# A change to a kernel

A Trainium2 kernel in Tile. Each change is traced through the code before it is run; then its result is given, and at the end why.

## The inputs

From the reference program:

~~~python
D_MODEL = 1024
BATCH = 1
SEQ = 256
DEPTH = 2
N_MIXERS = 4
PLE_DIM = 256
ALPHA = (2 * DEPTH) ** 0.25
BETA = (8 * DEPTH) ** -0.25
LN_EPS = 1e-5
RMS_EPS = 1e-6
FOX_HEADS = 16
FOX_HEAD_DIM = D_MODEL // FOX_HEADS
Q_BLOCK = 128
LRU_WIDTH = 1280
LRU_BLOCKS = 10
LRU_BLOCK_DIM = LRU_WIDTH // LRU_BLOCKS
LRU_CONV = 4
LRU_C = 8.0
CONF_KERNEL = 31
GDN_HEADS = 8
GDN_HEAD_DIM = D_MODEL // GDN_HEADS
GDN_CONV = 4
GDN_CHUNK = 64
D_FF = 2816
N_EXPERTS = 8
TOP_K = 2
D_EXPERT = 3584
MOE_BLOCK = 256
N_FOX = len(range(0, DEPTH, N_MIXERS))
N_LRU = len(range(1, DEPTH, N_MIXERS))
N_CONV = len(range(2, DEPTH, N_MIXERS))
N_GDN = len(range(3, DEPTH, N_MIXERS))
N_DENSE = len(range(0, DEPTH, 2))
N_MOE = len(range(1, DEPTH, 2))
kernel_name = "hybrid_fox_rglru_conformer_gdn_moe_trunk"
~~~

The reference program's inputs, by name, type and shape:

~~~text
x: float32 [1, 256, 1024]
p: float32 [2, 1, 256, 256]
ln_mix_g: float32 [2, 1024]
ln_mix_b: float32 [2, 1024]
ln_ffn_g: float32 [2, 1024]
ln_ffn_b: float32 [2, 1024]
ple_w: float32 [2, 256, 1024]
ple_gate_w: float32 [2, 1024, 1024]
fox_w_in: float32 [1, 1024, 3088]
fox_b_f: float32 [1, 16]
fox_w_out: float32 [1, 1024, 1024]
lru_w_in: float32 [1, 1024, 2560]
lru_conv_w: float32 [1, 4, 1280]
lru_conv_b: float32 [1, 1280]
lru_w_a: float32 [1, 10, 128, 128]
lru_b_a: float32 [1, 1280]
lru_w_x: float32 [1, 10, 128, 128]
lru_b_x: float32 [1, 1280]
lru_lambda: float32 [1, 1280]
lru_w_out: float32 [1, 1280, 1024]
cv_w_in: float32 [0, 1024, 2048]
cv_b_in: float32 [0, 2048]
cv_dw_w: float32 [0, 31, 1024]
cv_dw_b: float32 [0, 1024]
cv_ln_g: float32 [0, 1024]
cv_ln_b: float32 [0, 1024]
cv_w_out: float32 [0, 1024, 1024]
cv_b_out: float32 [0, 1024]
gdn_w_in: float32 [0, 1024, 4112]
gdn_conv_w: float32 [0, 4, 3072]
gdn_a_log: float32 [0, 8]
gdn_dt_bias: float32 [0, 8]
gdn_norm_g: float32 [0, 128]
gdn_w_out: float32 [0, 1024, 1024]
ffn_w_gu: float32 [1, 1024, 5632]
ffn_w_down: float32 [1, 2816, 1024]
moe_w_router: float32 [1, 1024, 8]
moe_b_router: float32 [1, 8]
moe_w_gu: float32 [1, 8, 1024, 7168]
moe_w_down: float32 [1, 8, 3584, 1024]
~~~

## The kernel

This version passes the check below. Parts that the changes do not touch are left out, as marked.

~~~python
from contextlib import ExitStack
import concourse.bass as bass
import concourse.tile as tile
from concourse import mybir
from concourse._compat import with_exitstack
F32 = mybir.dt.float32
F32R = mybir.dt.float32r
BF16 = mybir.dt.bfloat16
I32 = mybir.dt.int32
U32 = mybir.dt.uint32
AF = mybir.ActivationFunctionType
ALU = mybir.AluOpType
AX = mybir.AxisListType
PSUM = bass.MemoryType.PSUM
P = 128
S = 256
NT = S // P
D = 1024
KD = D // P
ALPHA = 4 ** 0.25
LN_EPS = 1e-5
HEADS = 16
DH = 64
D_FF = 2816
PLE = 256
LRU_W = 1280
LRU_B = LRU_W // P
N_EXP = 8
D_EXP = 3584
# ... lines 30 to 38 stand in the diff
    def __init__(self, nc, pool):
# ... lines 40 to 45 stand in the diff
        i = len(self.raws)
        src, _, loads = self.todo[i]
        if self.pool2 is not None and i % (N_RAW + N_RAW2) >= N_RAW:
            raw = self.pool2.tile(list(src.shape), F32, tag="raw2", name=f"raw{i}", bufs=N_RAW2)
        else:
            raw = self.pool.tile(list(src.shape), F32, tag="raw", name=f"raw{i}", bufs=N_RAW)
        step = src.shape[1] // loads
        for q in range(loads):
            self.nc.sync.dma_start(raw[:, q * step:(q + 1) * step, :], src[:, q * step:(q + 1) * step, :])
        self.raws.append(raw)
    def _split_one(self):
        nc, n = self.nc, len(self.parts)
        i, q = divmod(n, 2)
        raw, (src, lo_engine, _) = self.raws[i], self.todo[i]
        half = src.shape[1] // 2
        shape = [P, half, src.shape[2]]
        hi = self.pool.tile(shape, F32R, tag="whi", name=f"whi{n}", bufs=N_PIECE)
        lo = self.pool.tile(shape, F32R, tag="wlo", name=f"wlo{n}", bufs=N_PIECE)
        piece = raw[:, q * half:(q + 1) * half, :]
        nc.scalar.copy(hi, piece)
        lo_engine.tensor_sub(lo, piece, hi.bitcast(F32))
        self.parts.append((hi, lo))
        if q:
            self.raws[i] = None
# ... lines 70 to 78 stand in the diff
        i = 2 * self.used
        halves = self.parts[i], self.parts[i + 1]
        self.parts[i] = self.parts[i + 1] = None
        half = self.todo[self.used][0].shape[1] // 2
        self.used += 1
        def w(k):
            hi, lo = halves[k // half]
            return hi[:, k % half, :], lo[:, k % half, :]
        return w
@with_exitstack
def hybrid_trunk_kernel(ctx: ExitStack, tc: tile.TileContext, x, p, ln_mix_g, ln_mix_b, ln_ffn_g, ln_ffn_b,
                        ple_w, ple_gate_w, fox_w_in, fox_b_f, fox_w_out, lru_w_in, lru_conv_w, lru_conv_b,
                        lru_w_a, lru_b_a, lru_w_x, lru_b_x, lru_lambda, lru_w_out, ffn_w_gu, ffn_w_down,
                        moe_w_router, moe_b_router, moe_w_gu, moe_w_down, out):
    nc = tc.nc
    V, A, T, G = nc.vector, nc.scalar, nc.tensor, nc.gpsimd
    consts = ctx.enter_context(tc.tile_pool(name="consts", bufs=1))
    keep = ctx.enter_context(tc.tile_pool(name="keep", bufs=1))
    wpool = ctx.enter_context(tc.tile_pool(name="wpool", bufs=1))
    ps = ctx.enter_context(tc.tile_pool(name="ps", bufs=1, space=PSUM))
    dense = ExitStack()
    act = dense.enter_context(tc.tile_pool(name="act", bufs=1))
    uid = [0]
    def nm(s):
        uid[0] += 1
        return f"{s}_{uid[0]}"
    def bank(tag):
        return ps.tile([P, 512], F32, tag=tag, name=nm(tag), bufs={"acc": 4, "mm": 2, "tr": 2}[tag])
    def slab(shape, dt=F32):
        return act.tile(shape, dt, tag="slab", name=nm("slab"), bufs=N_SLAB)
    def x_tile():
        return keep.tile([P, D], F32, tag="x", name=nm("x"), bufs=4)
    HALF = [slice(0, 512), slice(512, 1024)]
    TOK = [slice(0, P), slice(P, 2 * P)]
    ws = Stream(nc, wpool)
# ... lines 114 to 117 left out
    def moe_cols(e, up, j, h):
        c = up * D_EXP + 512 * j
        return moe_w_gu[0, e][512 * h:512 * (h + 1), c:c + 512].rearrange("(k p) n -> p k n", p=P)
    def add_ple(i, lo=None):
        ws.add(rows(ple_w[i], 0), lo)
    def add_gate(i):
        for c in range(4):
            ws.add(cols(ple_gate_w[i], 256 * c))
    for g in range(2):
        for part in range(3):
            for c in range(2):
                ws.add(cols(fox_w_in[0], part * D + g * 512 + c * 256), loads=1 if g + part + c else 2)
    for c in range(4):
        ws.add(rows(fox_w_out[0], 256 * c))
    add_ple(0, G)
    NJ = D_FF // 256
    for j in range(NJ):
        ws.add(cols(ffn_w_gu[0], 256 * j), None if j else G)
        ws.add(cols(ffn_w_gu[0], D_FF + 256 * j))
        if 0 < j < NJ - 1:
            ws.add(rows(ffn_w_down[0], 256 * (j - 1)))
    for j in (NJ - 2, NJ - 1):
        ws.add(rows(ffn_w_down[0], 256 * j))
    add_gate(0)
    for j in range(5):
        ws.add(cols(lru_w_in[0], LRU_W + 256 * j))
    for j in range(5):
        ws.add(cols(lru_w_in[0], 256 * j))
    for j in range(5):
        ws.add(rows(lru_w_out[0], 256 * j))
    LAST = N_EXP * NG
    def new_pair(s):
        return 0 < s < LAST and s % (2 * NG) == 0
    def add_gu(s, up):
        if s < LAST:
            ws.add(moe_cols(s // NG, up, s % NG, 0), None if s + up else G)
            ws.add(moe_cols(s // NG, up, s % NG, 1), None if s + up else G)
    def add_down(s):
        if s:
# ... lines 157 to 162 stand in the diff
            add_down(s)
        else:
# ... lines 165 to 172 stand in the diff
        t = x_tile()
# ... lines 174 to 180 stand in the diff
    G.iota(diff_i, pattern=[[1, P]], base=0, channel_multiplier=-1)
    ident = consts.tile([P, P], F32, name="ident")
    V.tensor_scalar(ident, diff_i, 0.0, None, op0=ALU.is_equal)
    ident_r = consts.tile([P, P], F32R, name="ident_r")
# ... lines 185 to 191 stand in the diff
    V.tensor_scalar(before, diff_i, 0.0, None, op0=ALU.is_gt)
    ones_b = consts.tile([P, P], BF16, name="ones_b")
    V.memset(ones_b, 1.0)
    maskc = consts.tile([P, P], BF16, name="maskc")
    V.tensor_scalar(maskc, diff_i, 0.0, NEG, op0=ALU.is_gt, op1=ALU.mult)
    slot_i = consts.tile([P, P], I32, name="slot_i")
    G.iota(slot_i, pattern=[[1, P]], base=0, channel_multiplier=0)
    slots = consts.tile([P, P], F32, name="slots")
# ... lines 200 to 218 stand in the diff
        T.matmul(o, ll, rh, start=False, stop=last)
    def tok_cols(o, xT, w, tb, k0=0, nk=KD, first=True, last=True):
        for k in range(nk):
# ... lines 222 to 237 stand in the diff
                        first and q == 0 and k == 0, last and q == n_p - 1 and k == 1)
    ln_gb = {}
    def load_ln(key, g, b):
        ts = []
        for v in (g, b):
            t = keep.tile([P, D], F32, tag="lngb", name=nm("lngb"), bufs=2)
            nc.sync.dma_start(t, v.rearrange("(o d) -> o d", o=1).broadcast_to([P, D]))
            ts.append(t)
        ln_gb[key] = ts
    def norm_stats(t, n, st):
        V.bn_stats(st[:, n, :], t[:, HALF[n]])
    def norm_apply(t, st, key):
        g, b = ln_gb[key]
        mv = keep.tile([P, 2], F32, tag="lnmv", name=nm("lnmv"), bufs=2)
# ... lines 252 to 262 stand in the diff
        t, st = x_tile(), new_stats()
# ... lines 264 to 271 stand in the diff
            t = keep.tile([P, PLE], F32, tag="praw", name=nm("praw"), bufs=2)
            nc.sync.dma_start(t, p[i, 0, TOK[tb], :])
            ts.append(t)
        return ts
    def p_transpose(ts):
        b = bank("tr")
        for tb in range(NT):
            for k in range(2):
                T.transpose(b[:, k * S + tb * P:k * S + (tb + 1) * P], ts[tb][:, k * P:(k + 1) * P], ident)
        hi = keep.tile([P, 2, S], F32R, tag="pTh", name=nm("pTh"), bufs=1)
        lo = keep.tile([P, 2, S], F32R, tag="pTl", name=nm("pTl"), bufs=1)
        bv = b.rearrange("p (k t) -> p k t", k=2)
        A.copy(hi, bv)
        V.tensor_sub(lo, bv, hi.bitcast(F32))
        return hi, lo
    def ple_proj(pT, new):
        ph, pl = pT
        w = ws.take()
        r = []
        for tb in range(NT):
            t = new()
            for n in range(2):
                b = bank("mm")
                for k in range(2):
                    hi, lo = w(k)
                    mm3(b, ph[:, k, TOK[tb]], pl[:, k, TOK[tb]], hi[:, HALF[n]], lo[:, HALF[n]], k == 0, k == 1)
# ... lines 298 to 311 stand in the diff
                done(tb, n)
    def log1p_exp_neg(z, shape, name):
        def t_(s):
            return consts.tile(shape, F32, name=f"{name}_{s}")
        e, d, q, q2, s = t_("e"), t_("d"), t_("q"), t_("q2"), t_("s")
        V.scalar_tensor_tensor(e, z, -1.0, z, op0=ALU.mult, op1=ALU.min)
        A.activation(e, e, AF.Exp)
# ... lines 319 to 321 left out
        V.tensor_mul(q2, q, q)
        V.tensor_scalar(s, q2, 2.0 / 15, 2.0 / 13, op0=ALU.mult, op1=ALU.add)
        for c in (11, 9, 7, 5, 3, 1):
            V.tensor_mul(s, s, q2)
            V.tensor_scalar_add(s, s, 2.0 / c)
        V.tensor_mul(s, s, q)
# ... lines 328 to 334 stand in the diff
    V.tensor_sub(wf_l, wf_raw, wf_h.bitcast(F32))
    fps = bank("tr")
# ... lines 337 to 343 stand in the diff
    for tb in range(NT):
        T.transpose(fzv[:, tb, :], fzT[:, TOK[tb]], ident[:HEADS, :HEADS])
    fz = consts.tile([P, NT, HEADS], F32, name="fz")
    V.tensor_copy(fz, fzv)
    l1 = log1p_exp_neg(fz, [P, NT, HEADS], "lf")
    logf = consts.tile([P, NT, HEADS], F32, name="logf")
    V.scalar_tensor_tensor(logf, fz, 0.0, l1, op0=ALU.min, op1=ALU.subtract)
# ... lines 351 to 358 stand in the diff
    ap = att.enter_context(tc.tile_pool(name="att", bufs=1))
    def in_proj(g):
        qk = {"q": [], "k": []}
        for which, crow, src in (("q", 64, cT), ("k", 65, ncT)):
            for c in range(2):
                t = slab([P, 4, S])
                G.memset(t[64:128, :, :], 0.0)
                G.memset(t[64:66, :, :], 1.0)
                h0 = g * 8 + c * 4
                nc.sync.dma_start(t[crow:crow + 1, :, :], src[h0:h0 + 4, :])
                w = ws.take()
                tv = t.rearrange("p (t two) s -> p t two s", two=2)
                b = bank("mm")
                bv = b.rearrange("p (t s) -> p t s", t=2)
                for u in range(2):
                    feat_cols(bv[:, u, :], xT, w, u)
                for two in range(2):
                    src_ps = bv[two * 64:(two + 1) * 64, :, :]
                    if which == "q":
                        A.mul(tv[0:64, :, two, :], src_ps, DH ** -0.5)
                    else:
                        V.tensor_copy(tv[0:64, :, two, :], src_ps)
                qk[which].append(t)
        vt = slab([P, NT, 512])
        w0, w1 = ws.take(), ws.take()
        for tb in range(NT):
            b = bank("mm")
            tok_cols(b[:, 0:256], xT, w0, tb)
            tok_cols(b[:, 256:512], xT, w1, tb)
            A.copy(vt[:, tb, :], b)
        return qk["q"], qk["k"], vt
    def attend(g, qs, ks, vt, oT):
        for tb in range(NT):
            nk = tb + 1
            hp = 4 // nk
            kw = nk * P
# ... lines 395 to 397 left out
            for h0 in range(0, 8, hp):
                if h0 % 4 == 0:
                    obs.append(bank("acc"))
                b = bank("mm")
                bv = b.rearrange("p (h s) -> p h s", h=hp)
                for h in range(hp):
                    hh = h0 + h
                    T.matmul(bv[:, h, :], qs[hh // 4][:, hh % 4, TOK[tb]], ks[hh // 4][:, hh % 4, 0:kw],
                             start=True, stop=False)
                    T.matmul(bv[:, h, kw - P:], ident_b, maskc, start=False, stop=True)
                V.tensor_reduce(nmx[:, h0:h0 + hp], bv, axis=AX.X, op=ALU.max, negate=True)
                pr = ap.tile([P, hp, kw], F32, tag="pr", name=nm("pr"), bufs=3)
                for h in range(hp):
                    A.activation(pr[:, h, :], bv[:, h, :], AF.Exp, bias=nmx[:, h0 + h:h0 + h + 1],
                                 accum_out=ssum[:, h0 + h:h0 + h + 1])
                pb = bank("tr")
                pv = pb.rearrange("p (h k q) -> p h k q", h=hp, k=nk)
                for h in range(hp):
                    for k in range(nk):
                        T.transpose(pv[:, h, k, :], pr[:, h, k * P:(k + 1) * P], ident)
                prT = ap.tile([P, hp, nk, P], F32, tag="prT", name=nm("prT"), bufs=3)
                V.tensor_copy(prT, pv)
                for h in range(hp):
                    hh = h0 + h
                    pair = (hh // 2) * P
                    for k in range(nk):
                        T.matmul(obs[-1][:, (hh % 4) * P:(hh % 4 + 1) * P], prT[:, h, k, :], vt[:, k, pair:pair + P],
# ... lines 425 to 431 stand in the diff
                obv = ob.rearrange("p (a two d) -> p a two d", two=2, d=DH)
                for two in range(2):
                    src = obv.rearrange("p (q w) two d -> p q w two d", w=2)[:, :, two, two, :]
                    V.tensor_mul(ov[:, 2 * q:2 * q + 2, two, :], src,
                                 rv[:, 2 * q:2 * q + 2, two, None].to_broadcast([P, 2, DH]))
            transposed(lambda k: o[:, k * P:(k + 1) * P], tb, oT[g])
    oT = new_xT()
    qkv = in_proj(0)
    p0 = p_load(0)
    load_ln("mix0", ln_mix_g[0], ln_mix_b[0])
    pT = p_transpose(p0)
# ... lines 443 to 445 left out
    att.close()
    def half_parts(yT, c, w):
        hi, lo = yT[c // 2]
        k = 2 * (c % 2)
        return hi[:, k:k + 2, :], lo[:, k:k + 2, :], w
    def accumulators():
        return [[bank("acc") for _ in range(2)] for _ in range(NT)]
    accs = accumulators()
    for c in range(2):
# ... lines 455 to 468 stand in the diff
    chan = consts.tile([80, P], F32, name="chan")
    nc.sync.dma_start(chan[0:40, :], lru_conv_w[0].rearrange("k (c p) -> (k c) p", p=P))
    for n, v in enumerate((lru_conv_b, lru_b_a, lru_b_x, lru_lambda)):
        nc.sync.dma_start(chan[40 + 10 * n:50 + 10 * n, :], v[0].rearrange("(c p) -> c p", p=P))
    wr_raw = consts.tile([P, KD, N_EXP], F32, name="wr_raw")
    nc.sync.dma_start(wr_raw, moe_w_router[0].rearrange("(k p) n -> p k n", p=P))
    br_b = consts.tile([P, N_EXP], F32, name="br_b")
    nc.sync.dma_start(br_b, moe_b_router.broadcast_to([P, N_EXP]))
    wax = []
    for c in range(0, LRU_B, 4):
        n = min(4, LRU_B - c)
        t = slab([P, 2, 4, P])
        for k, w in enumerate((lru_w_a, lru_w_x)):
            nc.sync.dma_start(t[:, k, 0:n, :], w[0][c:c + n].rearrange("n i j -> i n j"))
        wax.append(t)
    ff = ExitStack()
    fp = ff.enter_context(tc.tile_pool(name="ff", bufs=1))
    accs = accumulators()
    def ff_up(j):
        wg, wu = ws.take(), ws.take()
        hh = fp.tile([P, 2, S], F32R, tag="hh", name=nm("hh"), bufs=3)
        hl = fp.tile([P, 2, S], F32R, tag="hl", name=nm("hl"), bufs=3)
        for c in range(2):
# ... lines 492 to 498 stand in the diff
            V.tensor_sub(hl[:, c, :], sl, hh[:, c, :].bitcast(F32))
        return hh, hl
    held = ff_up(0)
    for j in range(1, NJ):
        h_new = ff_up(j)
        if j < NJ - 1:
            part = (*held, ws.take())
            for tb in range(NT):
                row_chunks(accs[tb], [part], tb, j == 1, False)
            held = h_new
    parts = [(*held, ws.take()), (*h_new, ws.take())]
    xT = new_xT()
# ... lines 511 to 517 stand in the diff
    b = bank("tr")
    T.transpose(b[:, 0:80], chan, ident[0:80, 0:80])
    ch = consts.tile([P, 80], F32, name="ch")
    V.tensor_copy(ch, b[:, 0:80])
# ... lines 522 to 528 stand in the diff
    V.tensor_add(sp8, sp8, l1)
    V.tensor_scalar_mul(sp8, sp8, -8.0)
    lru = ExitStack()
    lp = lru.enter_context(tc.tile_pool(name="lru", bufs=1))
    GRP = [range(0, 4), range(4, 8), range(8, 10)]
    def blocks():
        t = [slab([P, 4, S]) for _ in range(3)]
# ... lines 536 to 540 left out
    def gates(c):
        b = bank("tr")
        T.matmul(b[:, 0:S], wax[c // 4][:, 0, c % 4, :], us[c], start=True, stop=True)
        T.matmul(b[:, S:2 * S], wax[c // 4][:, 1, c % 4, :], us[c], start=True, stop=True)
        A.activation(rs_[c], b[:, 0:S], AF.Sigmoid, bias=ch[:, 50 + c:51 + c])
        sig.append(A.activation(is_[c], b[:, S:2 * S], AF.Sigmoid, bias=ch[:, 60 + c:61 + c]))
        G.tensor_mul(is_[c], is_[c], us[c])
# ... lines 548 to 579 stand in the diff
                    u, m = ut[q][:, 0:n, :], rt[q][:, 0:n, :]
# ... lines 581 to 587 stand in the diff
                    n = len(grp)
                    m = rt[q][:, 0:n, :]
                    sq_i = A.activation(m, m, AF.Sqrt)
                    V.tensor_mul(it[q][:, 0:n, :], it[q][:, 0:n, :], m)
# ... lines 592 to 601 stand in the diff
            A.activation(ge, gv, AF.Gelu_apprx_tanh)
        for t in range(2):
# ... lines 604 to 615 stand in the diff
    self32 = persist([P, NT, N_EXP], F32, "self32")
    wt = persist([P, NT, N_EXP], F32, "wt")
    posm = persist([P, NT, N_EXP], F32, "posm")
# ... lines 619 to 625 stand in the diff
                T.transpose(b[:, k * P:(k + 1) * P], x3[tb][:, h * 512 + k * P:h * 512 + (k + 1) * P], ident)
            (V.tensor_copy if h else A.copy)(x3T[:, 4 * h:4 * h + 4, :], b.rearrange("p (k t) -> p k t", k=4))
        def small(s, w=N_EXP, dt=F32):
            return consts.tile([P, w], dt, tag=s, name=nm(s), bufs=2)
        lgT_ps = bank("tr")
        for k in range(KD):
            T.matmul(lgT_ps[0:N_EXP, 0:P], wr_raw[:, k, :], x3T[:, k, :], start=k == 0, stop=k == KD - 1)
        lgT = consts.tile([N_EXP, P], F32, tag="lgT", name=nm("lgT"), bufs=2)
        V.tensor_copy(lgT, lgT_ps[0:N_EXP, 0:P])
        lg_ps = bank("tr")
        T.transpose(lg_ps[:, 0:N_EXP], lgT, ident[0:N_EXP, 0:N_EXP])
# ... lines 637 to 648 left out
        if tb:
            T.matmul(o, ones_b, sel[:, 0, :], start=True, stop=False)
        T.matmul(o, before, sel[:, tb, :], start=tb == 0, stop=True)
        V.scalar_tensor_tensor(posm[:, tb, :], o, 1.0, self32[:, tb, :], op0=ALU.add, op1=ALU.mult)
        V.tensor_scalar_add(posm[:, tb, :], posm[:, tb, :], -1.0)
        def weights():
            w1, w2 = small("w1", 1), small("w2", 1)
            V.tensor_sub(w2, mx[:, 1:2], mx[:, 0:1])
            A.activation(w2, w2, AF.Exp)
            V.tensor_scalar_add(w1, w2, 1.0)
            V.reciprocal(w1, w1)
            V.tensor_mul(w2, w2, w1)
            V.tensor_scalar_mul(s1, s1, w1)
            V.scalar_tensor_tensor(wt[:, tb, :], s2, w2, s1, op0=ALU.mult, op1=ALU.add)
        return weights
    pos_ps = bank("mm")
# ... lines 665 to 676 stand in the diff
        A.copy(x3h[tb], x3[tb])
        (V if tb else G).tensor_sub(x3l[tb], x3[tb], x3h[tb].bitcast(F32))
    def gather(e0):
        oh = []
        for tb in range(NT):
            t = mp.tile([P, 2 * CAP], F32R, tag=f"oh{tb}", name=nm("oh"), bufs=1)
            for e in range(2):
                V.tensor_scalar(t[:, e * CAP:(e + 1) * CAP], slots, posm[:, tb, e0 + e:e0 + e + 1], None,
                                op0=ALU.is_equal)
            oh.append(t)
        xe = [(mp.tile([P, 4, S], F32R, tag="xe", name=nm("xe"), bufs=4),
               mp.tile([P, 4, S], F32R, tag="xe", name=nm("xe"), bufs=4)) for _ in range(2)]
        for d in range(KD):
            b = bank(("tr", "mm")[d % 2])
            for part, src in enumerate((x3h, x3l)):
                for tb in range(NT):
                    T.matmul(b[:, part * S:(part + 1) * S], src[tb][:, d * P:(d + 1) * P], oh[tb],
                             start=tb == 0, stop=tb == NT - 1)
            A.copy(xe[d // 4][0][:, d % 4, :], b[:, 0:S])
            V.tensor_copy(xe[d // 4][1][:, d % 4, :], b[:, S:2 * S])
        ohT = []
        for e in range(2):
            b = bank("tr")
            br = b.bitcast(F32R)
            for tb in range(NT):
                T.transpose(br[:, TOK[tb]], oh[tb][:, e * CAP:(e + 1) * CAP], ident_r)
            t = mp.tile([P, S], F32R, tag="ohT", name=nm("ohT"), bufs=4)
            A.copy(t, b[:, 0:S])
            ohT.append(t)
        return xe, ohT
    def moe_gu_half(o, xe, col, k0):
        tok_cols(o, xe, ws.take(), col, k0, 4, k0 == 0, k0 == 4)
    def moe_h_transpose(h):
        b = bank("tr")
        for k in range(4):
            T.transpose(b[:, k * P:(k + 1) * P], h[:, k * P:(k + 1) * P], ident)
        hT = mp.tile([P, 4, P], F32R, tag="hT", name=nm("hT"), bufs=1)
        hTl = mp.tile([P, 4, P], F32R, tag="hTl", name=nm("hTl"), bufs=1)
        bv = b.rearrange("p (k t) -> p k t", k=4)
        A.copy(hT, bv)
        V.tensor_sub(hTl, bv, hT.bitcast(F32))
        return hT, hTl
    def moe_down(y, hT, hTl, j):
        ch_ = [ws.take()]
        for c in range(2):
            for n in range(2):
                for k in range(2):
                    hi, lo = ch_[c](k)
                    mm3(y[n], hT[:, 2 * c + k, :], hTl[:, 2 * c + k, :], hi[:, HALF[n]], lo[:, HALF[n]],
                        j == 0 and c == 0 and k == 0, j == NG - 1 and c == 1 and k == 1)
# ... lines 727 to 748 stand in the diff
            V.tensor_scalar_add(pz, posm[:, tb, e:e + 1], -float(CAP))
            t = lt.tile([P, CAP], F32R, tag=f"oh{tb}", name=nm("oh"), bufs=1)
            V.tensor_scalar(t, slots, pz, None, op0=ALU.is_equal)
            oh.append(t)
        for d in range(KD):
            b = bank("mm")
            for n, src in enumerate((x3h, x3l)):
                for tb in range(NT):
                    T.matmul(b[:, 0:CAP], src[tb][:, d * P:(d + 1) * P], oh[tb],
                             start=n == 0 and tb == 0, stop=n == 1 and tb == NT - 1)
            V.tensor_copy(xe[:, d * CAP:(d + 1) * CAP], b[:, 0:CAP])
        V.memset(y, 0.0)
        for j in range(NG):
            gu = []
            for up in range(2):
# ... lines 764 to 808 stand in the diff
    for tb in range(NT):
        t = x_tile()
        A.mul(t, x3[tb], ALPHA)
        acc.append(t)
    cnt_ps = pos_ps[0:1, 32:32 + N_EXP]
    for tb in range(NT):
        T.matmul(cnt_ps, ones_b[:, 0:1], sel[:, tb, :], start=tb == 0, stop=tb == NT - 1)
    V.tensor_copy(cnt[:, 0:N_EXP], cnt_ps)
    V.tensor_reduce(cnt[:, N_EXP:N_EXP + 1], cnt_ps, axis=AX.X, op=ALU.max)
    h = hT = y = None
    for s in range(LAST + 1):
        e, j = divmod(s, NG)
        pe, pj = divmod(s - 1, NG)
# ... lines 822 to 824 left out
        if pj == 0:
            y = [bank("acc") for _ in range(2)]
        def down():
            hT = moe_h_transpose(h)
            return hT
        if new_pair(s):
            pairs[e // 2] = gather(e)
            hT = moe_h_transpose(h)
            moe_down(y, *hT, pj)
        if s < LAST:
            xe = pairs[e // 2][0]
            gb = bank("mm")
            moe_gu_half(gb, xe, e % 2, 0)
        if s and not new_pair(s):
            hT = moe_h_transpose(h)
        if s < LAST:
            moe_gu_half(gb, xe, e % 2, 4)
            sl = mp.tile([P, 512], F32, tag="sl", name=nm("sl"), bufs=2)
            A.activation(sl, gb, AF.Silu)
# ... lines 844 to 850 stand in the diff
            moe_gu_half(ub, xe, e % 2, 4)
# ... lines 852 to 860 stand in the diff
        st = new_stats()
        for n in range(2):
            norm_stats(acc[tb], n, st)
        norm_apply(acc[tb], st, "ffn1")
# ... lines 865 to 871 stand in the diff
        "lru_lambda", "lru_w_out", "ffn_w_gu", "ffn_w_down", "moe_w_router", "moe_b_router", "moe_w_gu",
        "moe_w_down"]
_OUTS = [((1, S, D), "float32")]
def kernel(**inputs):
    import numpy as _np
    import concourse.bacc as _bacc
# ... lines 878 to 882 left out
    for name in _INS:
        a = _np.ascontiguousarray(inputs[name])
        arrays[f"in_{name}_dram"] = a
        args.append(nc.dram_tensor(f"in_{name}_dram", a.shape, _mybir.dt.from_np(a.dtype), kind="ExternalInput").ap())
    for i, (shape, dtype) in enumerate(_OUTS):
        dt = _mybir.dt.from_np(_np.dtype(dtype))
        args.append(nc.dram_tensor(f"out_{i}_dram", shape, dt, kind="ExternalOutput").ap())
# ... lines 890 to 894 left out
~~~

## The check

Each version is built for the chip and then run in the instruction-level simulator with its race detector on. The run must end, and the outputs must be finite and agree with the reference within bounds. A version can fail by a data race, a semaphore race, a deadlock, NaN or inf, wrong values, a read of memory that it has not written, or a refusal by the build. The simulator fills memory that was never written with NaN and refuses most reads of bytes that still belong to an earlier tile. Tile gives a tile its slot at its first write; tiles of one tag take their slots in the order in which the code first writes them, while other ready work may be reordered; a deadlock over slots is found when the kernel is built.

## Change 1, to the kernel above

~~~diff
--- before.py
+++ after.py
@@ -30,9 +30,9 @@
 NG = D_EXP // 512
 CAP = 128
 NEG = -1.0e30
-N_RAW = 4
-N_RAW2 = 2
-N_PIECE = 6
+N_RAW = 5
+N_RAW2 = 4
+N_PIECE = 5
 N_SLAB = 16
 LATE_STEP = (N_EXP - 2) * NG + 4
 class Stream:
@@ -40,6 +40,7 @@
         self.nc, self.pool, self.pool2 = nc, pool, None
         self.todo, self.raws, self.parts = [], [], []
         self.used = 0
+        self.limit = None
     def add(self, src, lo=None, loads=1):
         self.todo.append((src, lo or self.nc.vector, loads))
     def _load_one(self):
@@ -70,9 +71,12 @@
     def ahead(self):
         n = len(self.todo)
         ring = N_RAW + (N_RAW2 if self.pool2 is not None else 0)
-        while len(self.raws) < min(n, self.used + N_PIECE // 2 + ring):
+        while len(self.raws) < min(n, self.used + (N_PIECE + 1) // 2 + ring):
             self._load_one()
-        while len(self.parts) < min(2 * n, 2 * self.used + N_PIECE):
+        upto = min(2 * n, 2 * self.used + max(N_PIECE, 2))
+        if self.limit is not None:
+            upto = min(upto, max(self.limit, 2 * self.used + 2))
+        while len(self.parts) < upto:
             self._split_one()
     def take(self):
         self.ahead()
@@ -157,6 +161,7 @@
             e, j = divmod(s - 1, NG)
             ws.add(rows(moe_w_down[0, e], 512 * j))
             ws.add(rows(moe_w_down[0, e], 512 * j + 256))
+    add_ple(1, G)
     for s in range(LAST + 1):
         if not new_pair(s):
             add_gu(s, 0)
@@ -165,8 +170,6 @@
             add_down(s)
             add_gu(s, 0)
         add_gu(s, 1)
-        if s == LAST - 3:
-            add_ple(1)
     add_gate(1)
     xcur = []
     for tb in range(NT):
@@ -174,7 +177,7 @@
         nc.sync.dma_start(t, x[0, TOK[tb], :])
         xcur.append(t)
     wf_raw = consts.tile([P, KD, HEADS], F32, name="wf_raw")
-    A.dma_start(wf_raw, fox_w_in[0][:, 3 * D:].rearrange("(k p) n -> p k n", p=P))
+    nc.sync.dma_start(wf_raw, fox_w_in[0][:, 3 * D:].rearrange("(k p) n -> p k n", p=P))
     bf = consts.tile([HEADS, 1], F32, name="bf")
     A.dma_start(bf, fox_b_f.rearrange("o h -> h o"))
     diff_i = consts.tile([P, P], I32, name="diff_i")
@@ -185,7 +188,9 @@
     V.tensor_scalar(ident_r, diff_i, 0.0, None, op0=ALU.is_equal)
     ident_b = consts.tile([P, P], BF16, name="ident_b")
     V.tensor_scalar(ident_b, diff_i, 0.0, None, op0=ALU.is_equal)
-    triu_ones = consts.tile([P, 2 * P], F32, name="triu_ones")
+    fox = x_tile()
+    triu_ones, fzT, cT, ncT = (fox[:, S * i:S * (i + 1)] for i in range(4))
+    fzT, cT, ncT = fzT[0:HEADS, :], cT[0:HEADS, :], ncT[0:HEADS, :]
     V.memset(triu_ones, 1.0)
     V.tensor_scalar(triu_ones[:, 0:P], diff_i, 0.0, None, op0=ALU.is_ge)
     before = consts.tile([P, P], BF16, name="before")
@@ -200,19 +205,26 @@
     V.tensor_copy(slots, slot_i)
     nhalf = consts.tile([P, 1], F32, name="nhalf")
     G.memset(nhalf, -0.5)
+    def splits_after(*ins):
+        with ExitStack() as st:
+            for i in ins:
+                st.enter_context(tc.issue_after(i.ins))
+            ws.limit = None
+            ws.ahead()
     def transposed(get, tb, dst):
         b = bank("tr")
         for k in range(4):
             T.transpose(b[:, k * P:(k + 1) * P], get(k), ident)
         bv = b.rearrange("p (k t) -> p k t", k=4)
         hi, lo = dst
-        A.copy(hi[:, :, TOK[tb]], bv)
-        V.tensor_sub(lo[:, :, TOK[tb]], bv, hi[:, :, TOK[tb]].bitcast(F32))
+        return (A.copy(hi[:, :, TOK[tb]], bv),
+                V.tensor_sub(lo[:, :, TOK[tb]], bv, hi[:, :, TOK[tb]].bitcast(F32)))
     def new_xT():
         return [(slab([P, 4, S], F32R), slab([P, 4, S], F32R)) for _ in range(2)]
     def x_transpose(xt, tb, dst, half=None):
         for h in range(2) if half is None else (half,):
-            transposed(lambda k: xt[:, h * 512 + k * P:h * 512 + (k + 1) * P], tb, dst[h])
+            ins = transposed(lambda k: xt[:, h * 512 + k * P:h * 512 + (k + 1) * P], tb, dst[h])
+        return ins
     def mm3(o, lh, ll, rh, rl, first, last):
         T.matmul(o, lh, rh, start=first, stop=False)
         T.matmul(o, lh, rl, start=False, stop=False)
@@ -222,16 +234,17 @@
             xh, xl = xT[(k0 + k) // 4]
             kk = (k0 + k) % 4
             mm3(o, xh[:, kk, TOK[tb]], xl[:, kk, TOK[tb]], *w(k), first and k == 0, last and k == nk - 1)
-    def feat_cols(o, xT, w, c):
+    def feat_cols(o, xT, w, c, k0=0, nk=KD, first=True, last=True):
         sl = slice(c * P, (c + 1) * P)
-        for k in range(KD):
+        for k in range(k0, k0 + nk):
             xh, xl = xT[k // 4]
             hi, lo = w(k)
-            mm3(o, hi[:, sl], lo[:, sl], xh[:, k % 4, :], xl[:, k % 4, :], k == 0, k == KD - 1)
+            mm3(o, hi[:, sl], lo[:, sl], xh[:, k % 4, :], xl[:, k % 4, :],
+                first and k == k0, last and k == k0 + nk - 1)
     def row_chunks(accs, parts, tb, first, last):
         n_p = len(parts)
-        for n in range(2):
-            for q, (yh, yl, w) in enumerate(parts):
+        for q, (yh, yl, w) in enumerate(parts):
+            for n in range(2):
                 for k in range(2):
                     hi, lo = w(k)
                     mm3(accs[n], yh[:, k, TOK[tb]], yl[:, k, TOK[tb]], hi[:, HALF[n]], lo[:, HALF[n]],
@@ -252,11 +265,12 @@
         V.bn_aggr(mv, st)
         rstd = keep.tile([P, 1], F32, tag="lnrs", name=nm("lnrs"), bufs=2)
         G.tensor_scalar_add(rstd, mv[:, 1:2], LN_EPS)
-        G.tensor_tensor(rstd, rstd, nhalf, op=ALU.pow)
+        ins = G.tensor_tensor(rstd, rstd, nhalf, op=ALU.pow)
         for ns in HALF:
             V.scalar_tensor_tensor(t[:, ns], t[:, ns], mv[:, 0:1], g[:, ns], op0=ALU.subtract, op1=ALU.mult)
         for ns in HALF:
             V.scalar_tensor_tensor(t[:, ns], t[:, ns], rstd, b[:, ns], op0=ALU.mult, op1=ALU.add)
+        return ins
     def new_stats():
         return keep.tile([P, 2, 6], F32, tag="lnst", name=nm("lnst"), bufs=2)
     def residual_norm(accs, xt, key):
@@ -264,8 +278,7 @@
         for n in range(2):
             V.scalar_tensor_tensor(t[:, HALF[n]], xt[:, HALF[n]], ALPHA, accs[n], op0=ALU.mult, op1=ALU.add)
             norm_stats(t, n, st)
-        norm_apply(t, st, key)
-        return t
+        return t, norm_apply(t, st, key)
     def p_load(i):
         ts = []
         for tb in range(NT):
@@ -298,14 +311,14 @@
                 A.copy(t[:, HALF[n]], b)
             r.append(t)
         return r
-    def ple_gate(xs, xT, ple, done):
+    def ple_gate(xs, xT, ple, new_sg, done):
         for n in range(2):
             w0, w1 = ws.take(), ws.take()
             for tb in range(NT):
                 b = bank("mm")
                 tok_cols(b[:, 0:256], xT, w0, tb)
                 tok_cols(b[:, 256:512], xT, w1, tb)
-                sg = keep.tile([P, 512], F32, tag="sg", name=nm("sg"), bufs=2)
+                sg = new_sg()
                 A.activation(sg, b, AF.Sigmoid)
                 V.tensor_mul(sg, sg, ple[tb][:, HALF[n]])
                 V.tensor_add(xs[tb][:, HALF[n]], xs[tb][:, HALF[n]], sg)
@@ -328,7 +341,8 @@
         return s
     xT = new_xT()
     for tb in range(NT):
-        x_transpose(xcur[tb], tb, xT)
+        ins = x_transpose(xcur[tb], tb, xT)
+    splits_after(*ins)
     wf_h = consts.tile([P, KD, HEADS], F32R, name="wf_h")
     wf_l = consts.tile([P, KD, HEADS], F32R, name="wf_l")
     A.copy(wf_h, wf_raw)
@@ -337,7 +351,6 @@
     for k in range(KD):
         xh, xl = xT[k // 4]
         mm3(fps[:HEADS, 0:S], wf_h[:, k, :], wf_l[:, k, :], xh[:, k % 4, :], xl[:, k % 4, :], k == 0, k == KD - 1)
-    fzT = consts.tile([HEADS, S], F32, name="fzT")
     V.tensor_scalar(fzT, fps[:HEADS, 0:S], bf, None, op0=ALU.add)
     fz_ps = bank("tr")
     fzv = fz_ps[:, 0:NT * HEADS].rearrange("p (t h) -> p t h", t=NT)
@@ -351,8 +364,6 @@
     cb = bank("tr")
     T.matmul(cb[:HEADS, 0:S], logf[:, 0, :], triu_ones, start=True, stop=False)
     T.matmul(cb[:HEADS, P:S], logf[:, 1, :], triu_ones[:, 0:P], start=False, stop=True)
-    cT = consts.tile([HEADS, S], F32, name="cT")
-    ncT = consts.tile([HEADS, S], F32, name="ncT")
     V.tensor_copy(cT, cb[:HEADS, 0:S])
     A.mul(ncT, cb[:HEADS, 0:S], -1.0)
     att = ExitStack()
@@ -425,7 +436,7 @@
                                  start=k == 0, stop=k == nk - 1)
             rs = ap.tile([P, 8], F32, tag="rs", name=nm("rs"), bufs=2)
             V.reciprocal(rs, ssum)
-            o = ap.tile([P, 512], F32, tag="o", name=nm("o"), bufs=2)
+            o = keep.tile([P, 512], F32, tag="yh", name=nm("o"), bufs=2)
             ov = o.rearrange("p (q two d) -> p q two d", two=2, d=DH)
             rv = rs.rearrange("p (q two) -> p q two", two=2)
             for q, ob in enumerate(obs):
@@ -455,14 +466,17 @@
         part = half_parts(oT, c, ws.take())
         for tb in range(NT):
             row_chunks(accs[tb], [part], tb, c == 0, False)
+    ws.limit = 2 * ws.used + 5
     parts = [half_parts(oT, c, ws.take()) for c in (2, 3)]
     xT = new_xT()
     x1 = []
     for tb in range(NT):
         row_chunks(accs[tb], parts, tb, False, True)
-        x1.append(residual_norm(accs[tb], xcur[tb], "mix0"))
+        t, ins = residual_norm(accs[tb], xcur[tb], "mix0")
+        x1.append(t)
         if tb == 0:
             x_transpose(x1[0], 0, xT)
+    splits_after(ins)
     ple = ple_proj(pT, lambda: slab([P, D]))
     x_transpose(x1[1], 1, xT)
     load_ln("ffn0", ln_ffn_g[0], ln_ffn_b[0])
@@ -492,7 +506,7 @@
             b = bank("mm")
             feat_cols(b[:, 0:S], xT, wg, c)
             feat_cols(b[:, S:2 * S], xT, wu, c)
-            sl = fp.tile([P, S], F32, tag="sl", name=nm("sl"), bufs=3)
+            sl = keep.tile([P, S], F32, tag=("yh", "yl")[c], name=nm("sl"), bufs=2)
             A.activation(sl, b[:, 0:S], AF.Silu)
             V.tensor_mul(sl, sl, b[:, S:2 * S])
             A.copy(hh[:, c, :], sl)
@@ -511,7 +525,8 @@
     x2 = []
     for tb in range(NT):
         row_chunks(accs[tb], parts, tb, False, True)
-        x2.append(residual_norm(accs[tb], x1[tb], "ffn0"))
+        t, ins = residual_norm(accs[tb], x1[tb], "ffn0")
+        x2.append(t)
         x_transpose(x2[tb], tb, xT)
     ff.close()
     load_ln("mix1", ln_mix_g[1], ln_mix_b[1])
@@ -522,7 +537,7 @@
     lam = ch[:, 70:80]
     sp8 = consts.tile([P, LRU_B], F32, name="sp8")
     xT3 = new_xT()
-    ple_gate(x2, xT, ple, lambda tb, n: x_transpose(x2[tb], tb, xT3, n))
+    ple_gate(x2, xT, ple, lambda: slab([P, 512]), lambda tb, n: x_transpose(x2[tb], tb, xT3, n))
     xT = xT3
     l1 = log1p_exp_neg(lam, [P, LRU_B], "sp")
     V.tensor_scalar(sp8, lam, -1.0, 0.0, op0=ALU.mult, op1=ALU.max)
@@ -548,32 +563,36 @@
         V.tensor_scalar_mul(rs_[c], rs_[c], sp8[:, c:c + 1])
     for j in range(5):
         w = ws.take()
-        b = bank("mm")
-        bv = b.rearrange("p (t s) -> p t s", t=2)
-        for t in range(2):
-            feat_cols(bv[:, t, :], xT, w, t)
+        if j == 0:
+            bv = [bank("acc")[:, 0:S] for _ in range(2)]
+            for k0 in (0, 4):
+                for t in range(2):
+                    feat_cols(bv[t], xT, w, t, k0, 4, k0 == 0, k0 == 4)
+        else:
+            b = bank("mm")
+            bv = [b[:, 0:S], b[:, S:2 * S]]
+            for t in range(2):
+                feat_cols(bv[t], xT, w, t)
         for t in range(2):
             c = 2 * j + t
             u = us[c]
-            A.activation(u, bv[:, t, :], AF.Identity, bias=ch[:, 40 + c:41 + c], scale=ch[:, 30 + c:31 + c])
+            A.activation(u, bv[t], AF.Identity, bias=ch[:, 40 + c:41 + c], scale=ch[:, 30 + c:31 + c])
             for k in range(3):
                 sh = 3 - k
-                V.scalar_tensor_tensor(u[:, sh:], bv[:, t, 0:S - sh], ch[:, 10 * k + c:10 * k + c + 1], u[:, sh:],
+                V.scalar_tensor_tensor(u[:, sh:], bv[t][:, 0:S - sh], ch[:, 10 * k + c:10 * k + c + 1], u[:, sh:],
                                        op0=ALU.mult, op1=ALU.add)
-        if j > 1:
-            gates(2 * j - 4)
-            gates(2 * j - 3)
+        for c in {2: (0, 1), 3: (2, 3), 4: (4, 5, 6, 7)}.get(j, ()):
+            gates(c)
     gate_ps = []
-    for j, tag in enumerate(("mm", "mm", "tr", "tr", "mm")):
+    for j, tag in enumerate(("acc", "mm", "mm", "tr", "tr")):
         w = ws.take()
         b = bank(tag)
         for t in range(2):
             feat_cols(b[:, t * S:(t + 1) * S], xT, w, t)
         gate_ps.append(b)
-        if j < 2:
-            gates(2 * j + 6)
-            gates(2 * j + 7)
-        if j == 1:
+        if j == 0:
+            gates(8)
+            gates(9)
             with tc.issue_after(sig[-1].ins):
                 for q, grp in enumerate(GRP):
                     n = len(grp)
@@ -581,7 +600,7 @@
                     A.activation(u, m, AF.Exp)
                     sq = slab([P, 4, S])
                     th = A.activation(sq[:, 0:n, :], m, AF.Tanh, scale=-1.0)
-                    A.activation(m, u, AF.Square)
+                    G.tensor_mul(m, u, u)
                     V.scalar_tensor_tensor(m, m, 1.0, sq[:, 0:n, :], op0=ALU.add, op1=ALU.mult)
             with tc.issue_after(th.ins):
                 for q, grp in enumerate(GRP):
@@ -592,10 +611,11 @@
                     for c in grp:
                         V.tensor_tensor_scan(rs_[c], us[c], is_[c], 0.0, op0=ALU.mult, op1=ALU.add)
     accs = accumulators()
+    pT = p_transpose(p_load(1))
     parts = []
     for j in range(5):
-        yh = lp.tile([P, 2, S], F32R, tag="yh", name=nm("yh"), bufs=2)
-        yl = lp.tile([P, 2, S], F32R, tag="yl", name=nm("yl"), bufs=2)
+        yh = keep.tile([P, 2, S], F32R, tag="yh", name=nm("yh"), bufs=2)
+        yl = keep.tile([P, 2, S], F32R, tag="yl", name=nm("yl"), bufs=2)
         ge = lp.tile([P, 2, S], F32, tag="ge", name=nm("ge"), bufs=2)
         gv = gate_ps[j].rearrange("p (t s) -> p t s", t=2)
         with tc.issue_after(sq_i.ins):
@@ -604,12 +624,18 @@
             V.tensor_mul(ge[:, t, :], ge[:, t, :], rs_[2 * j + t])
         A.copy(yh, ge)
         V.tensor_sub(yl, ge, yh.bitcast(F32))
+        if j == 3:
+            ws.limit = 2 * ws.used + 5
         parts.append((yh, yl, ws.take()))
         if j < 3:
             for tb in range(NT):
                 row_chunks(accs[tb], parts, tb, j == 0, False)
             parts = []
     lru.close()
+    dense.close()
+    moe = ExitStack()
+    mp = moe.enter_context(tc.tile_pool(name="moe", bufs=1))
+    ws.pool2 = mp
     def persist(shape, dt, name):
         return consts.tile(shape, dt, name=name)
     sel = persist([P, NT, N_EXP], BF16, "sel")
@@ -619,7 +645,7 @@
     cnt = persist([1, N_EXP + 1], I32, "cnt")
     x3, acc = [], []
     def route(tb):
-        x3T = keep.tile([P, KD, P], F32, tag="x", name=nm("x3T"), bufs=4)
+        x3T = keep.tile([P, KD, P], F32, tag=("x", "lngb")[tb], name=nm("x3T"), bufs=(4, 2)[tb])
         for h in range(2):
             b = bank("tr")
             for k in range(4):
@@ -665,12 +691,12 @@
     wts = []
     for tb in range(NT):
         row_chunks(accs[tb], parts, tb, False, True)
-        x3.append(residual_norm(accs[tb], x2[tb], "mix1"))
+        t, ins = residual_norm(accs[tb], x2[tb], "mix1")
+        x3.append(t)
+        if tb:
+            splits_after(ins)
+            ple = ple_proj(pT, x_tile)
         wts.append(route(tb))
-    dense.close()
-    moe = ExitStack()
-    mp = moe.enter_context(tc.tile_pool(name="moe", bufs=1))
-    ws.pool2 = mp
     x3h = [mp.tile([P, D], F32R, name=f"x3h{tb}") for tb in range(NT)]
     x3l = [mp.tile([P, D], F32R, name=f"x3l{tb}") for tb in range(NT)]
     for tb in range(NT):
@@ -727,22 +753,24 @@
             if c == 0:
                 ch_.append(ws.take())
     def moe_split(y):
-        yh = mp.tile([P, D], F32R, tag="yh", name=nm("yh"), bufs=1)
-        yl = mp.tile([P, D], F32R, tag="yl", name=nm("yl"), bufs=1)
+        r = []
         for n in range(2):
-            A.copy(yh[:, HALF[n]], y[n])
-            V.tensor_sub(yl[:, HALF[n]], y[n], yh[:, HALF[n]].bitcast(F32))
-        return yh, yl
-    def moe_combine(e, ohT, yh, yl):
+            yh = keep.tile([P, 512], F32R, tag="yh", name=nm("yh"), bufs=2)
+            yl = keep.tile([P, 512], F32R, tag="yl", name=nm("yl"), bufs=2)
+            A.copy(yh, y[n])
+            V.tensor_sub(yl, y[n], yh.bitcast(F32))
+            r.append((yh, yl))
+        return r
+    def moe_combine(e, ohT, ys):
         for tb in range(NT):
-            for n in range(2):
+            for n, (yh, yl) in enumerate(ys):
                 b = bank("acc")
-                T.matmul(b, ohT[:, TOK[tb]], yl[:, HALF[n]], start=True, stop=False)
-                T.matmul(b, ohT[:, TOK[tb]], yh[:, HALF[n]], start=False, stop=True)
+                T.matmul(b, ohT[:, TOK[tb]], yl, start=True, stop=False)
+                T.matmul(b, ohT[:, TOK[tb]], yh, start=False, stop=True)
                 V.scalar_tensor_tensor(acc[tb][:, HALF[n]], b, wt[:, tb, e:e + 1], acc[tb][:, HALF[n]],
                                        op0=ALU.mult, op1=ALU.add)
     def late_expert(lt, big, e):
-        xe, y, w0, w1 = big
+        xe, y, w0, w1, h, hT = big
         oh = []
         for tb in range(NT):
             pz = lt.tile([P, 1], F32, tag="pz", name=nm("pz"), bufs=2)
@@ -764,45 +792,42 @@
                 b = bank("mm")
                 for k in range(KD):
                     w = (w0, w1)[k % 2]
-                    nc.sync.dma_start(w[:, HALF[0]], moe_cols(e, up, j, k // 4)[:, k % 4, :])
-                    T.matmul(b, xe[:, k * CAP:(k + 1) * CAP], w[:, HALF[0]], start=k == 0, stop=k == KD - 1)
+                    nc.sync.dma_start(w, moe_cols(e, up, j, k // 4)[:, k % 4, :])
+                    T.matmul(b, xe[:, k * CAP:(k + 1) * CAP], w, start=k == 0, stop=k == KD - 1)
                 gu.append(b)
-            h = lt.tile([P, 512], F32, tag="sl", name=nm("sl"), bufs=1)
             A.activation(h, gu[0], AF.Silu)
             V.tensor_mul(h, h, gu[1])
             b = bank("mm")
             for k in range(4):
                 T.transpose(b[:, k * P:(k + 1) * P], h[:, k * P:(k + 1) * P], ident)
-            hT = lt.tile([P, 4, P], F32, tag="hT", name=nm("hT"), bufs=1)
-            V.tensor_copy(hT, b.rearrange("p (k t) -> p k t", k=4))
+            V.tensor_copy(hT, b)
             for k in range(4):
-                w = (w0, w1)[k % 2]
-                nc.sync.dma_start(w, moe_w_down[0, e][(4 * j + k) * P:(4 * j + k + 1) * P, :])
-                for n in range(2):
+                for n, w in enumerate((w0, w1)):
+                    nc.sync.dma_start(w, moe_w_down[0, e][(4 * j + k) * P:(4 * j + k + 1) * P, HALF[n]])
                     b = bank("mm")
-                    T.matmul(b, hT[:, k, :], w[:, HALF[n]], start=True, stop=True)
+                    T.matmul(b, hT[:, k * P:(k + 1) * P], w, start=True, stop=True)
                     V.tensor_add(y[:, HALF[n]], y[:, HALF[n]], b)
         for tb in range(NT):
             b = bank("mm")
             T.transpose(b[:, 0:P], oh[tb].bitcast(F32), ident)
-            ohT = lt.tile([P, 4, P], F32, tag="hT", name=nm("ohT"), bufs=1)
-            V.tensor_copy(ohT[:, 0, :], b[:, 0:P])
+            V.tensor_copy(hT[:, 0:P], b[:, 0:P])
             for n in range(2):
                 b = bank("mm")
-                T.matmul(b, ohT[:, 0, :], y[:, HALF[n]], start=True, stop=True)
+                T.matmul(b, hT[:, 0:P], y[:, HALF[n]], start=True, stop=True)
                 V.scalar_tensor_tensor(acc[tb][:, HALF[n]], b, wt[:, tb, e:e + 1], acc[tb][:, HALF[n]],
                                        op0=ALU.mult, op1=ALU.add)
     def value(c):
         return nc.values_load(cnt[0:1, c:c + 1], min_val=0, max_val=S,
                               skip_runtime_bounds_check_because="an expert gets at most all tokens")
     def late_experts():
-        big = [x_tile(), x_tile()] + [keep.tile([P, D], F32, tag="lngb", name=nm("lngb"), bufs=2) for _ in range(2)]
+        big = [keep.tile([P, D], F32, tag="lngb", name=nm("late"), bufs=2) for _ in range(2)]
+        big += [keep.tile([P, 512], F32, tag=t, name=nm("late"), bufs=2) for t in ("yh", "yl")]
+        big += [mp.tile([P, 512], F32, tag="sl", name=nm("late"), bufs=2), mp.tile([P, 512], F32, tag="hT", name=nm("late"), bufs=1)]
         with tc.tile_pool(name="late", bufs=1) as lt:
             with tc.If(value(N_EXP) > CAP):
                 for e in range(N_EXP):
                     with tc.If(value(e) > CAP):
                         late_expert(lt, big, e)
-    p1 = p_load(1)
     pairs = {0: gather(0)}
     for w in wts:
         w()
@@ -844,7 +869,7 @@
         if s and not new_pair(s):
             moe_down(y, *hT, pj)
         if s and pj == NG - 1:
-            yh, yl = moe_split(y)
+            ys = moe_split(y)
         if s < LAST:
             ub = bank("mm")
             moe_gu_half(ub, xe, e % 2, 0)
@@ -852,9 +877,7 @@
             V.tensor_mul(sl, sl, ub)
             h = sl
         if s and pj == NG - 1:
-            moe_combine(pe, pairs[pe // 2][1][pe % 2], yh, yl)
-        if s == LAST - 3:
-            ple = ple_proj(p_transpose(p1), x_tile)
+            moe_combine(pe, pairs[pe // 2][1][pe % 2], ys)
     xT = [(mp.tile([P, 4, S], F32R, tag="xe", name=nm("xe"), bufs=4),
            mp.tile([P, 4, S], F32R, tag="xe", name=nm("xe"), bufs=4)) for _ in range(2)]
     for tb in range(NT):
@@ -865,7 +888,7 @@
         x_transpose(acc[tb], tb, xT)
     def store(tb, n):
         nc.sync.dma_start(out[0, TOK[tb], HALF[n]], acc[tb][:, HALF[n]])
-    ple_gate(acc, xT, ple, store)
+    ple_gate(acc, xT, ple, lambda: mp.tile([P, 512], F32, tag="sl", name=nm("sg"), bufs=2), store)
     moe.close()
 _INS = ["x", "p", "ln_mix_g", "ln_mix_b", "ln_ffn_g", "ln_ffn_b", "ple_w", "ple_gate_w", "fox_w_in", "fox_b_f",
         "fox_w_out", "lru_w_in", "lru_conv_w", "lru_conv_b", "lru_w_a", "lru_b_a", "lru_w_x", "lru_b_x",
~~~

### Trace

Step 1, the hunks in order.
- N_RAW 4→5, N_RAW2 2→4, N_PIECE 6→5. These are the depths of tags raw, raw2, whi and wlo.
- `Stream.limit` and new bounds in `ahead`.
- `add_ple(1, G)` moves ahead of the MoE stream.
- wf_raw moves to the sync queue.
- triu_ones, fzT, cT and ncT become views of one tag "x" tile.
- `splits_after`. `transposed`, `x_transpose`, `norm_apply` and `residual_norm` now return instructions.
- feat_cols takes a k range. row_chunks swaps its n and q loops.
- ple_gate takes `new_sg`. Attention's o, the FFN's sl, and the yh/yl tiles move to keep tags yh/yl.
- The LRU uses "acc" banks, gates are rescheduled, and Square becomes `G.tensor_mul`.
- dense.close and the moe pool come earlier. x3T of tb 1 takes tag "lngb".
- The layer-1 ple_proj moves before `route(1)` and writes x_tile tiles.
- moe_split and moe_combine use half tiles. late_expert buffers come from lngb, yh, yl, sl and hT.

Step 2, the stream. `upto = 2*used + 5`. At used=0 parts 0..4 are made, and weight 0 needs 0 and 1. Two weights held at once need parts 2u..2u+3, four of the five slots. Part 2u+3 reuses the slot of 2u-2, which belongs to a weight already consumed. Would three held weights be needed anywhere? The pairs are `w0, w1`, `wg, wu` and the two last `parts`. In moe_down the second take follows the c==0 matmuls. Nowhere in the printed lines are three held.

Step 3, the limit. Before the last fox_out pair used=14, so limit=33. The take at used=15 has upto = min(35, max(33, 32)) = 33, and needs 30 and 31, which exist. After both takes used=16. `splits_after(ins)` clears the limit and makes parts 33..36, which reuse the slots of 28..31. The edge on `ins` touches GpSimd only. Part 33's low half is the ple weight's GpSimd sub, and it follows the pow of tb=1. That pow needs only parts up to 31, so no loop closes.

Step 4, raws. The first `ahead` traces min(n, 0+3+5) = 8 loads on 5 slots. Raw 7 needs raw 2 released, whose second half is part 5, which needs part 0's readers. Those readers need weight 0 and xT only. That chain ends.

Step 5, stream order. The adds now put ple(1) after lru_w_out and before the MoE weights. The takes are five lru_w_out, then ple_proj at tb==1, then the MoE. The count agrees. Removing the take at `s == LAST - 3` matches the removed add.

Step 6, the fox tile. `V.memset(triu_ones, 1.0)` covers columns 0..255 before the partial write. fzT, cT and ncT occupy columns 256.., 512.. and 768.., on partitions 0..15, and each is written by a full tensor_scalar, copy or mul before it is read. Nothing reads the other bytes. The triu matmuls read [P, 256], all written.

Step 7, PSUM. gate_ps takes acc, mm, mm, tr, tr, while j=0's conv input uses two acc banks, whose readers are the u computations. `accs = accumulators()` wants four acc banks, one of which is gate_ps[0], and it is freed by j=0's gelu. `pT = p_transpose(p_load(1))` wants a tr bank while gate_ps[3] and gate_ps[4] hold both. The gelu of j=3 frees one. It needs slots yh/yl and ge, and accs matmuls of j<3, none of which need pT. pT is read only in ple_proj, so this one resolves.

Step 8, closing dense early. After `dense.close()` the remaining work reads yh/yl (keep), x2 (keep), accs (PSUM) and pT (keep). No printed line touches a slab afterwards.

Step 9, space in the MoE phase, in KiB.
- keep: x 16, lngb 8, yh and yl 8, praw 2, pTh and pTl 4, small 0.3, giving 38.3.
- wpool: 5·8 + 5·4·2 = 80.
- moe: x3h/x3l 16, xe 16, oh 2, ohT 4, hT/hTl 4, sl 4, raw2 32, giving 78.
- consts: about 9.3 from the printed tiles. late: about 1.1.
The sum is about 206.7 against the roughly 208 usable that the Trainium skill's SBUF page gives. This is tight, but the printed tiles fit.

Step 10, tag "x", `bufs=4`. First writes in code order are xcur0, xcur1, fox, x1[0], x1[1], x2[0], x2[1], x3[0], x3T(0), x3[1], ple[0], ple[1], acc[0], acc[1].
- x1[0] takes the fourth slot. x1[1] takes fox's, free after the in_proj DMAs.
- x2[0] takes xcur0's, free after x1[0]'s residual. x2[1] takes xcur1's.
- x3[0] takes x1[0]'s, and x3T(0) takes x1[1]'s.
- x3[1] takes x2[0]'s.
- ple[0] and ple[1] take x2[1]'s and x3T(0)'s slots.
Now the four slots hold x3[0], x3[1], ple[0] and ple[1].

Step 11. Does anything free one before acc[0]? The accumulators are written by unchanged lines: `t = x_tile()`, `A.mul(t, x3[tb], ALPHA)`. acc[0]'s first write is this A.mul. It reads x3[0], so x3[0] cannot be released before it runs. x3[1] is read by the next A.mul, whose own acc[1] tile must come after acc[0] in the tag's order. ple[0] and ple[1] are read in `V.tensor_mul(sg, sg, ple[tb][:, HALF[n]])` inside `ple_gate(acc, xT, ple, ...)`. That call traces reads of xT made from acc after all experts, so it depends on acc[0]. Every holder therefore waits on acc[0]'s write, and acc[0] waits on a holder.

Step 12. Did the old version have this loop? There ple was made at `s == LAST - 3`, after acc existed and x3 was dead. At acc[0] the live x tiles were x3[0] and x3[1] only, both x3T tiles being finished. The move of ple_proj creates the loop. Sending x3T of tb 1 to "lngb" and taking late_experts' buffers off x_tile removes two other users of the tag, but not acc. No hunk alters x_tile's `bufs=4` or the A.mul lines.

Step 13, remaining places. `yh`/`yl` half tiles in moe_split are each written whole. `G.tensor_mul(m, u, u)` has only SBUF operands, legal for GpSimd. hT in late_expert is now flat [P, 512], with matching indices. row_chunks' flags start at q==0, k==0 and stop at the last q, k==1 for each bank, so each accumulation group stays whole with the loops swapped.

Step 14, weighing. The slot cycle on tag "x" holds on every schedule, since five tiles must be live in four slots at the first A.mul. It would be met while the kernel is built, before any value is computed. The space sum is the only rival, and it fits by about a KiB. The forecast is a deadlock over slots.

Verdict before the run: it deadlocks (chance of passing: 4 in 100).

### Result

The version deadlocked.

~~~text
DeadlockException: Deadlock detected!
Tile x_378_5067 (needed by I-5068, InstActivation from kernel.py::836) is waiting for a slot of tag 'x' of pool 'keep' (bufs=4); all of that tag's slots are held by x_318_4764, x_334_4846, x_338_4887, x_341_4904.
Tile oh_595_9266 (needed by I-9267, InstTensorScalarPtr from kernel.py::710) is waiting for a slot of tag 'oh0' of pool 'moe' (bufs=1); all of that tag's slots are held by oh_473_7094.
Tile oh_596_9269 (needed by I-9270, InstTensorScalarPtr from kernel.py::710) is waiting for a slot of tag 'oh1' of pool 'moe' (bufs=1); all of that tag's slots are held by oh_474_7097.
Tile acc_435_6216 (needed by I-6284, InstMatmult from kernel.py::229) is waiting for a slot of tag 'acc' of pool 'ps' (bufs=4); all of that tag's slots are held by acc_431_6200, acc_432_6204, acc_433_6208, acc_434_6212.
Tile hT_445_6392 (needed by I-6394, InstTensorCopy from kernel.py::742) is waiting for a slot of tag 'hT' of pool 'moe' (bufs=1); all of that tag's slots are held by hT_439_6246.
Tile whi249_6398 (needed by I-6400, InstTensorCopy from kernel.py::66) is waiting for a slot of tag 'whi' of pool 'wpool' (bufs=5); all of that tag's slots are held by whi236_6225, whi237_6252, whi238_6256, whi239_6276, whi248_6371.
Tile raw133_6365 (needed by I-6366, InstDMACopy from kernel.py::55) is waiting for a slot of tag 'raw2' of pool 'moe' (bufs=4); all of that tag's slots are held by raw124_6124, raw125_6155, raw131_6319, raw132_6341.
Tile raw135_6420 (needed by I-6421, InstDMACopy from kernel.py::55) is waiting for a slot of tag 'raw' of pool 'wpool' (bufs=5); all of that tag's slots are held by raw126_6177, raw127_6219, raw128_6250, raw129_6274, raw130_6296.
If the tiles on a line above must be live at the same time, raise bufs= for their tag or give some of them another tag.
  line 913, in kernel: with _tile.TileContext(nc) as tc:
~~~

## Trying a fix

Step 11 found this fault: x_378 is acc[0]; holders x_318, x_334, x_338, x_341 are x3[0], x3[1], ple[0], ple[1], with bufs=4. Scaling x3 in place supplies acc without a fifth tile; the remaining lines follow from experts stalled on acc.

~~~diff
--- before.py
+++ after.py
@@ -833,7 +833,6 @@
         w()
     for tb in range(NT):
-        t = x_tile()
-        A.mul(t, x3[tb], ALPHA)
-        acc.append(t)
+        A.mul(x3[tb], x3[tb], ALPHA)
+        acc.append(x3[tb])
     cnt_ps = pos_ps[0:1, 32:32 + N_EXP]
     for tb in range(NT):
~~~

Only x3[0], x3[1], ple[0] and ple[1] then stay live in four slots, and no space is added. The in-place write must follow the reads of route and of x3h/x3l; all are traced earlier, so Tile orders them. The printed lines read no unscaled x3 afterwards. What remains is a second fault, most likely in the late-expert buffers or the tail, which the build had not yet scheduled. Chance of passing: 80 in 100.

The patched version passed the check.

The run confirms that the four slots now suffice and that the in-place scaling gives values within bounds; the patched version was not run on a chip. The second fault that the try named, in the late-expert buffers or the tail, did not appear. The patch cures the fault and keeps every hunk of the change. The scaling must now wait for the earlier reads of x3. The run does not show whether any expert exceeded CAP, so `late_expert` may be unexercised.

## Why change 1 failed

The deciding rule, given with the check, is that a tag's tiles are first written in code order, and each needs a free slot at that write. A tile that the write itself reads cannot free its slot for it. Before the change, `if s == LAST - 3:` protected these lines: the ple tiles were made only after acc had been written and x3 was dead.

On a chip. The build stops while the instructions are being ordered, so no program exists and nothing reaches a chip.

The trace in hindsight. The forecast of a deadlock over slots was right. Steps 10 and 11 decided it: step 10 supplied the holders, and step 11 followed each to a read that is part of the first write of acc[0] or waits on it. Step 12 rightly found the earlier placement of ple_proj safe.

The patched version keeps the stream depths, the PSUM reassignment and the early close of dense. Its pass therefore settles, for the check and for these hunks together, the doubts of steps 2 to 4, 7 and 8, and whether the space of step 9 suffices. Step 9's consts figure was a sum over printed tiles, with some lines left out, so its margin of about a KiB was partly a guess.

To carry over. When a change makes a tile of a shared tag earlier or keeps it live longer, take each later first write in that tag and count the earlier tiles whose last use cannot come before it. These and the new tile together must not exceed `bufs`. An operand of the same tag that the write itself reads belongs in the count, since it cannot give up its slot first.
